# A hybrid block: paired delta-rule recurrent heads, gated mixing, output projection

A Trainium2 kernel in Tile, and a series of changes to it. Each change is traced through the code, then its result is given.

Weights stream through `prefetch` and are split into high and low parts. TensorE projects them with tokens held in SBUF as steps of the generator `flow`, which `fill` and `until` interleave with the other work. For each pair of heads `prepare` builds decays, masked products `gt` and transposes, `invert` solves the triangular blocks of two pairs, and the operands are stashed in the DRAM tiles `opd`. `recur` then loads one chunk of all pairs at a time and carries the state through nine chunks, after which the mixed result is projected, added to the tokens and normalised. TensorE follows the order of the text, Tile orders data between engines and slots, and `later` with `run_pending` decides where delayed transfers stand in the text.

## The inputs

The reference program's inputs, by name, type and shape:

~~~text
x: float32 [1, 512, 2048]
meta_tokens: float32 [16, 2048]
norm_in_g: float32 [1, 2048]
w_in: float32 [1, 2048, 8320]
mu_shift: float32 [1, 4224]
w0: float32 [1, 1024]
w_lora_up: float32 [1, 64, 1024]
a0: float32 [1, 1024]
a_lora_up: float32 [1, 64, 1024]
k_k: float32 [1, 1024]
k_a: float32 [1, 1024]
r_k: float32 [1, 16, 64]
lnx_g: float32 [1, 1024]
lnx_b: float32 [1, 1024]
conv_w: float32 [1, 3, 1024]
w_out: float32 [1, 2048, 2048]
norm_f_g: float32 [2048]
~~~

## The kernel

This version passes the check below. Parts that the changes do not touch are left out, as marked.

~~~python
from contextlib import ExitStack, nullcontext
import numpy as np
import concourse.bass as bass
import concourse.tile as tile
from concourse import mybir
from concourse._compat import with_exitstack
F32 = mybir.dt.float32
F32R = mybir.dt.float32r
I32 = mybir.dt.int32
AF = mybir.ActivationFunctionType
ALU = mybir.AluOpType
AX = mybir.AxisListType
PSUM = bass.MemoryType.PSUM
DRAM = bass.MemoryType.DRAM
P = 128
DM = 2048
KT = DM // P
SEQ = 512
META = 16
L = SEQ + META
CH = 64
NCH = SEQ // CH + 1
LP = NCH * CH
NPAIR = 8
ALPHA = -0.3032653298563167
RMS_EPS = 1e-6
LNX_EPS = 64e-5
C_ID, C_GM, C_BM, C_HS, C_ON = 0, 128, 384, 512, 514
C_N = 515
V_NG, V_MU, V_W0, V_A0, V_KK, V_KA, V_LG, V_LB, V_RK, V_CW = 0, 16, 49, 57, 65, 73, 81, 89, 97, 105
V_N = 129
BLK = CH * 16 + 16
OPW = 10 * CH
O_AR, O_G, O_UV, O_B = 0, 128, 384, 512
SCR = NCH * 8 * BLK + 64
FW = dict(
    evac=34, start=1062, lora=2200, gram=8000, gram_b=13500, gram2=5500, misc=2000, v=2000, vt=1000, solve=24500, solve_first=30000,
    tr=3200, lev=3000, cp=4200, out=1500, begin=20100, p=2900, u=2900, s=5200, last=3700, mix=2600,
)
AHEAD, WEIGHTS = 6000, 3000
SLOT, XROW, OUT_AT = 1152, 640, 112
def _constants():
    c = np.zeros((P, C_N), np.float32)
    c[:, C_ID : C_ID + P] = np.eye(P)
    s = np.arange(CH)[:, None]
    t = np.arange(CH)[None, :]
    strict = (s < t).astype(np.float32)
    incl = (s <= t).astype(np.float32)
    u = np.concatenate([-strict, incl], 1)
    v = np.concatenate([strict, incl], 1)
    gm = np.zeros((P, 2, P), np.float32)
    gm[:CH, 0], gm[CH:, 0] = v, u
    gm[:CH, 1], gm[CH:, 1] = u, v
    c[:, C_GM : C_GM + 256] = gm.reshape(P, 256)
    head = (np.arange(P) // CH)[:, None]
    c[:, C_BM : C_BM + P] = head != (np.arange(P) // CH)[None, :]
    c[:, C_HS : C_HS + 2] = head != np.arange(2)[None, :]
    c[:, C_ON] = 1.0
    m = np.zeros((P, CH), np.int32)
    q = s // 16
# ... lines 61 to 64 left out
def hymba_kernel(ctx: ExitStack, tc: tile.TileContext, xt, xtok, front, w_in, w_out, pv, lup, cst, msk, gf, out):
    nc = tc.nc
    ctx.enter_context(tc.manual_schedule(engines={mybir.EngineType.PE}))
    cp = ctx.enter_context(tc.tile_pool(name="cp", bufs=1))
    dp = ctx.enter_context(tc.tile_pool(name="dp", bufs=2, space=DRAM))
    wp = ctx.enter_context(tc.tile_pool(name="wp", bufs=3))
    pvt = cp.tile([P, V_N], F32, name="pvt")
    mhalf = cp.tile([P, 8], F32, name="mhalf")
    nc.gpsimd.memset(mhalf, -0.5)
    opd = [dp.tile([NCH * P * OPW], F32, tag=f"opd{j}", name=f"opd{j}", bufs=1) for j in range(NPAIR)]
    rbd = [dp.tile([P, SEQ], F32, tag=f"rbd{j}", name=f"rbd{j}", bufs=1) for j in range(NPAIR)]
    gated = [dp.tile([P, SEQ], F32, tag=f"gated{j}", name=f"gated{j}", bufs=1) for j in range(NPAIR)]
    yd = dp.tile([2 * NPAIR * CH, SEQ], F32, tag="yd", name="yd", bufs=1)
    mixd = {j: dp.tile([P, SEQ], F32, tag=f"mixd{j}", name=f"mixd{j}", bufs=1) for j in range(NPAIR, KT)}
    def col(off, i=0):
        return pvt[:, off + i : off + i + 1]
    def rsqrt(y, v):
        nc.gpsimd.tensor_tensor(out=y, in0=v, in1=mhalf[:, 0 : v.shape[1]], op=ALU.pow)
    stream = []
    plan = [("lora", 0), ("k", 0), ("r", 0), ("B", 0), ("v", 0), ("k", 1), ("r", 1), ("v", 1), ("g", 0), ("g", 1)]
    for j in range(0, NPAIR, 2):
        if j:
            plan += [(what, i) for i in (j, j + 1) for what in ("k", "r", "v")] + [("g", j), ("g", j + 1)]
        plan += [(what, j // 2) for what in ("C", "h", "B", "gc") if j or what != "B"]
    plan += [(what, i) for i in range(4, NPAIR) for what in ("C", "h", "B", "gc")]
    tile_of = {"r": 0, "k": 8, "v": 16, "g": 24, "lora": 32, "B": 33, "C": 41, "h": 49, "gc": 57}
# ... lines 91 to 94 left out
    N_IN = len(stream)
    def column(j):
        what = plan[j][0]
        return {"B": 0, "gc": 0, "C": 16}.get(what, 80)
# ... lines 99 to 101 left out
    def slot(name, at):
        t = wp.tile([P, SLOT], F32R, tag="w", name=name, bufs=6)
        return t[:, at : at + 512], t[:, at + 512 : at + 1024]
    def slot_of(q):
        if q >= 2 * N_IN:
            return slot(f"w{q}", OUT_AT)
        n = q // 2
        return slot(f"w{q}", column(n % 4 if n < 8 else n // 2))
    def split_w(q, rq, eng):
        hi, lo = slot_of(q)
        nc.scalar.copy(hi, rq)
        low[q] = eng.tensor_tensor(out=lo, in0=rq, in1=hi.bitcast(F32), op=ALU.subtract).ins
        quarters[q] = (hi, lo)
    def prefetch(upto):
        while state["next"] < min(upto, len(stream) if chain else N_IN):
            j = state["next"]
            raw = chain[j - N_IN] if j >= N_IN else wp.tile([P, 1024], F32, tag="raw", name=f"wr{j}", bufs=3)
            state["dma"] = nc.sync.dma_start(raw, stream[j]).ins
            with tc.high_priority(offset=WEIGHTS):
                for q in range(2):
                    split_w(2 * j + q, raw[:, q * 512 : (q + 1) * 512], nc.gpsimd if q and 10 < j < N_IN else nc.vector)
            state["next"] = j + 1
    keep = ctx.enter_context(tc.tile_pool(name="keep", bufs=1, side="right"))
    ph2 = ExitStack()
    cq = ph2.enter_context(tc.tile_pool(name="cq", bufs=1, side="right", reuse_waits="tile"))
    ph1 = ExitStack()
    xp = ph1.enter_context(tc.tile_pool(name="xp", bufs=1))
    xh = xp.tile([P, KT, XROW], F32R, name="xh")
    xl = xp.tile([P, KT, XROW], F32R, name="xl")
    rs = xp.tile([P, L], F32, name="rs")
    la = cq.tile([P, 2, L], F32R, name="la")
    ones = cq.tile([P, P + 2], F32R, name="ones")
    omm = cq.tile([P, 33], F32, name="omm")
    hv = cq.tile([P, 6, 8], F32, name="hv")
    hl = cp.tile([P, 2, 8], F32, name="hl")
    smask = cq.tile([P, NCH, CH], F32, name="smask")
    cs = cq.tile([P, C_N], F32, name="cs")
    ms = cq.tile([P, CH], I32, name="ms")
    ident = cs[:, C_ID : C_ID + P]
    gmask = cs[:, C_GM : C_GM + 256].rearrange("p (h c) -> p h c", h=2)
    pm = ph1.enter_context(tc.tile_pool(name="pm", bufs=4, space=PSUM))
    pz = ph1.enter_context(tc.tile_pool(name="pz", bufs=2, space=PSUM))
    pi = ph1.enter_context(tc.tile_pool(name="pi", bufs=1, space=PSUM))
    scr_x = [dp.tile([SCR], F32, tag=f"sx{b}", name=f"sx{b}", bufs=1) for b in range(2)]
    tp = ph1.enter_context(tc.tile_pool(name="tp", bufs=1))
    def tr(name, dt=F32):
        return cq.tile([P, LP], dt, tag="tr", name=name, bufs=5)
    def tm(name):
        return tp.tile([P, L], F32, tag="tm", name=name, bufs=3)
    warm = tp.tile([P, 1], F32, name="warm")
    nc.gpsimd.memset(warm, 0.0)
    cold = tp.tile([P, 512], F32, tag="tm", name="cold", bufs=3)
    nc.vector.memset(cold, 0.0)
    pwarm = pi.tile([P, 512], F32, tag="ser", name="pwarm")
    for _ in range(2):
        nc.tensor.matmul(pwarm, cold[:, 0:P], cold, start=True, stop=True)
    accd = cq.tile([P, L], F32, tag="k", name="accd")
    raw = {}
    def view(tag, n):
        dims = {
            "v": [P, LP], "vs": [P, NCH, CH], "ar": [P, NCH, 2, CH], "bk": [P, NCH, 3, CH], "g": [P, SEQ],
            "r0": [P, SEQ], "xT0": [P, NCH, CH], "xT1": [P, NCH, CH], "e1": [P, NCH, CH + 1], "bt": [P, 2, NCH - 1, CH],
        }.get(tag, [P, 2, NCH, P])
        t = cq.tile(dims, F32, tag=tag, name=f"in_{tag}")
        return bass.AP(tensor=t.tensor, offset=t.offset, ap=[list(t.ap[0]), [1, n]])
    def load_x(tag, a, n):
        t = view(tag, n * L)
        nc.sync.dma_start(t.rearrange("p (k l) -> p k l", k=n), xt[:, a : a + n, :])
        for k in range(n):
            raw[a + k] = t[:, k * L : (k + 1) * L]
    def split_x(kt, cols=slice(0, L)):
        gain = ng[:, kt : kt + 1]
        nc.scalar.activation(xh[:, kt, cols], raw[kt][:, cols], AF.Copy, scale=gain)
        return nc.vector.scalar_tensor_tensor(
            out=xl[:, kt, cols], in0=raw[kt][:, cols], scalar=gain, in1=xh[:, kt, cols].bitcast(F32),
            op0=ALU.mult, op1=ALU.subtract,
        ).ins
    def square_x(kt, first=False):
        sq = accd if first else tr(f"sqx{kt}")[:, 0:L]
        nc.scalar.activation(sq, raw[kt], AF.Square)
        if not first:
            nc.vector.tensor_tensor(out=accd, in0=accd, in1=sq, op=ALU.add)
    def load_w(n, tag):
        t = view(tag, 512)
        nc.sync.dma_start(t, stream[n][:, 512:1024])
        return t
    def split_piece(n, a, t):
        hi, lo = quarters[2 * n]
        cols = slice(a, a + t.shape[1])
        nc.scalar.copy(hi[:, cols], t)
        nc.vector.tensor_tensor(out=lo[:, cols], in0=t, in1=hi[:, cols].bitcast(F32), op=ALU.subtract)
# ... lines 193 to 273 left out
    HALF = SEQ // 2
    FULL = ((0, HALF), (HALF, L))
    TAIL = ((0, HALF), (HALF, SEQ + 2))
    REAL = ((0, SEQ),)
    PLACED = ((0, SEQ, META), (SEQ, SEQ + 2, META - 2), (SEQ + 2, L, 0))
# ... lines 279 to 291 left out
    def banks(ranges, name, pool, tag):
        return [pool.tile([P, b - a], F32, tag=tag, name=f"ps_{name}_{r}") for r, (a, b) in enumerate(ranges)]
    def main(j, ranges, name):
        prefetch(2 * j + 4)
        ps = banks(ranges, name, pm, "main")
        for k4 in range(4):
            if k4 == 1:
                prefetch(2 * j + 5)
            for r in range(len(ranges)):
                yield from steps(ps, ranges, k4, 4 * j + k4, rs_=(r,))
        return ps
    def scaled(ranges, ps, dst, base):
        for (a, b), p in zip(ranges, ps):
            for c, d, t in PLACED:
                c0, d0 = max(a, c), min(b, d)
                if c0 < d0:
                    o = t + c0 - c - base
                    nc.vector.tensor_tensor(
                        out=dst[:, o : o + d0 - c0], in0=p[:, c0 - a : d0 - a], in1=rs[:, c0:d0], op=ALU.mult
                    )
    def shift_full(ps, m, name, dst):
        pr = cq.tile([P, L + 1], F32, tag="pr", name=f"pr_{name}", bufs=2)
# ... lines 314 to 321 left out
    def shift_real(ps, m, name, dst):
        pr = cq.tile([P, L + 1], F32, tag="pr", name=f"pr_{name}", bufs=2)
        scaled(TAIL, ps, pr, 14)
        sh = tm(f"sh_{name}")[:, 0:SEQ]
        nc.scalar.activation(sh, pr[:, 1 : SEQ + 1], AF.Copy, scale=col(V_MU, m))
        nc.vector.scalar_tensor_tensor(
            out=dst, in0=pr[:, 2 : SEQ + 2], scalar=omm[:, m : m + 1], in1=sh, op0=ALU.mult, op1=ALU.add
        )
    def padded(t):
        return (((0, META), t[:, 0:META]), ((META, L), t[:, CH:LP]))
    def gate(g, name):
        th = tm(f"th_{name}")[:, 0:SEQ]
        nc.scalar.activation(th, g, AF.Tanh, scale=0.5)
        nc.vector.scalar_tensor_tensor(out=g, in0=th, scalar=1.0, in1=g, op0=ALU.add, op1=ALU.mult)
# ... lines 336 to 346 left out
    def behind_of(what):
        return tc.issue_after(state.pop(what)) if what in state else nullcontext()
    def use(what, i, ps):
        if what == "lora":
            use_lora(ps)
        elif what in ("k", "v"):
            t = cq.tile([P, LP], F32, tag=what, name=f"{what}{i}")
# ... lines 354 to 356 left out
        elif what in ("r", "g"):
            t = cq.tile([P, SEQ], F32, tag=f"r{i % 2}" if what == "r" else "g", name=f"{what}{i}")
# ... lines 359 to 367 left out
        elif what == "h":
# ... lines 369 to 374 left out
            cv = tp.tile([P, SEQ], F32, tag="cw", name=f"cv{i}")
# ... lines 376 to 383 left out
        elif what == "B":
            b = tm(f"b{i}")[:, 0:SEQ] if i else cq.tile([P, SEQ], F32, name="b0")
# ... lines 386 to 403 left out
    def token_scale_sums():
        pss = pi.tile([P, 8], F32, tag="misc", name="pss")
        for j, (a, b) in enumerate(((0, 128), (128, 256), (256, 384), (384, 512), (512, L))):
            nc.tensor.matmul(pss[0 : b - a, j : j + 1], accd[:, a:b], cs[:, C_ON : C_ON + 1], start=True, stop=True)
        var = tp.tile([P, 3, 8], F32, tag="nv", name="var0")
# ... lines 409 to 413 left out
        yb = cq.tile([P, 5, P], F32, tag="gt0", name="yb")
# ... lines 415 to 418 left out
    def token_scale(yb, part):
        prs = pi.tile([P, 512], F32, tag="misc", name="prs")
        if part == 0:
            for j in range(4):
                nc.tensor.transpose(prs[:, j * P : (j + 1) * P], yb[:, j], ident)
            nc.vector.tensor_copy(rs[:, 0:512], prs)
        else:
            nc.tensor.transpose(prs[:, 0:META], yb[0:META, 4], ident[0:META, 0:META])
            nc.vector.tensor_copy(rs[:, 512:L], prs[:, 0:META])
    def mains():
# ... lines 429 to 431 left out
        pd = [pi.tile([P, SEQ], F32, tag="ser", name="ps_B0")]
# ... lines 433 to 472 left out
    def later(ns, fn):
        pending.append((clock[0] + ns, fn))
        pending.sort(key=lambda e: e[0])
    def run_pending(upto):
        while pending and pending[0][0] <= upto:
            fn = pending.pop(0)[1]
            with tc.issue_after(state["dma"]):
                fn()
    def step():
        t = next(flow, None)
        if t is None:
            run_pending(float("inf"))
        else:
            clock[0] += t
            run_pending(clock[0])
        return t
    def fill(ns):
        while ns > 0:
            seen = len(ready)
            t = step()
            if t is None:
                return
            ns -= t
            if len(ready) > seen:
                ns += FW["evac"]
    def until(*key):
        while key not in ready:
            step()
    def low_rank(i, j, up, w0, name, pad):
# ... lines 502 to 504 left out
        for a, b in ((0, 272), (272, L)):
            z = pz.tile([P, b - a], F32, tag="tz", name=f"{name}_{a}")
# ... lines 507 to 516 left out
    def ahead():
        return tc.high_priority(offset=AHEAD)
    def c3(t):
        return t.rearrange("p (c s) -> p c s", s=CH)
    def lora_up(i):
        raw = cq.tile([P, 2, P], F32, tag="lur", name=f"lur{i}")
        hi = cq.tile([P, 2, P], F32R, tag="luh", name=f"luh{i}")
        lo = cq.tile([P, 2, P], F32R, tag="lul", name=f"lul{i}")
        nc.sync.dma_start(raw, lup[i])
        nc.scalar.copy(hi, raw)
        nc.vector.tensor_tensor(out=lo, in0=raw, in1=hi.bitcast(F32), op=ALU.subtract)
        return hi, lo
    def split(t, name, n):
        hi = tr(f"{name}_h", F32R)[:, 0:n]
        lo = tr(f"{name}_l", F32R)[:, 0:n]
        nc.scalar.copy(hi, t)
        nc.vector.tensor_tensor(out=lo, in0=t, in1=hi.bitcast(F32), op=ALU.subtract)
        return hi, lo
    heads = [(h, slice(64 * h, 64 * h + 64), slice(64 - 64 * h, 128 - 64 * h)) for h in range(2)]
    place = [(i % 2) * 4 + i // 2 for i in range(NPAIR)]
    dd = keep.tile([P, NCH, NPAIR], F32, name="dd")
    def spot(i, row, rows_n, c0, cn, step, o, n):
        d = opd[i]
        return bass.AP(
            tensor=d.tensor, offset=d.offset + (c0 * P + row) * OPW + o, ap=[[OPW, rows_n], [step * P * OPW, cn], [1, n]]
        )
    def stash(i, src, o, n, row=0, rows_n=P, c0=0, cn=NCH, step=1):
        nc.sync.dma_start(spot(i, row, rows_n, c0, cn, step, o, n), src)
    def behind(dst, src):
        with tc.issue_after(state["dma"]):
            nc.sync.dma_start(dst, src)
    def stash_later(ns, *a):
        later(ns, lambda: stash(*a))
    def prepare(i):
        p = i % 2
        until("k", i)
        k = got["k", i]
        ar = cq.tile([P, NCH, 2, CH], F32, tag="ar", name=f"ar{i}")
        bk = cq.tile([P, NCH, 3, CH], F32, tag="bk", name=f"bk{i}")
        e1 = cq.tile([P, NCH, CH + 1], F32, tag="e1", name=f"e1{i}")
        up = lora_up(i)
        fill(FW["start"] if i else 6700)
        tz = low_rank(i, 0, up, hv[:, 0, i : i + 1], f"tz{i}", -1.0)
        ta = low_rank(i, 1, up, hv[:, 1, i : i + 1], f"ta{i}", 0.0)
        nc.gpsimd.tensor_scalar(out=tz, in0=tz, scalar1=1.0, scalar2=None, op0=ALU.add)
        cc = tr(f"cc{i}")
        nc.vector.tensor_tensor_scan(cc, smask.rearrange("p c s -> p (c s)"), tz, 0.0, op0=ALU.mult, op1=ALU.add)
        nc.gpsimd.memset(e1[:, :, 0:1], 1.0)
        nc.scalar.activation(e1[:, :, 1 : CH + 1], c3(cc), AF.Exp, scale=ALPHA)
        e2 = tr(f"e2{i}")
        nc.scalar.activation(e2, cc, AF.Exp, scale=-ALPHA)
        te = tr(f"te{i}")
        nc.vector.scalar_tensor_tensor(out=te, in0=ta, scalar=1.0, in1=e2, op0=ALU.add, op1=ALU.mult)
        nc.vector.scalar_tensor_tensor(
            out=bk[:, :, 1], in0=c3(k), scalar=hv[:, 2, i : i + 1], in1=c3(te), op0=ALU.mult, op1=ALU.mult
        )
        nc.scalar.copy(bk[0:64, 0 : NCH - 1, 2], bk[64:128, 0 : NCH - 1, 1])
        nc.gpsimd.tensor_scalar(
            out=ta, in0=ta, scalar1=hv[:, 3, i : i + 1], scalar2=hv[:, 4, i : i + 1], op0=ALU.mult, op1=ALU.add
        )
# ... lines 577 to 579 left out
        nc.vector.tensor_tensor(out=ta, in0=ta, in1=k, op=ALU.mult)
        nc.vector.tensor_tensor(out=bk[:, :, 0], in0=c3(ta), in1=c3(e2), op=ALU.mult)
        nc.scalar.copy(bk[64:128, :, 2], bk[64:128, :, 0])
        nc.scalar.copy(bk[64:128, 0 : NCH - 1, 0], bk[0:64, 0 : NCH - 1, 1])
        nc.gpsimd.tensor_copy(dd[:, :, place[i]], e1[:, :, CH])
        nc.gpsimd.memset(ar[:, 0, 1], 0.0)
        until("r", i)
# ... lines 587 to 592 left out
        )
        sq = tr(f"sq{i}")
        nc.scalar.activation(sq, k, AF.Square, scale=col(V_KK, i))
        sqh, sql = split(sq, f"sq{i}", LP)
        rh, rl = split(r, f"rk{i}", SEQ)
        shift = {0: 2000, 1: 2500, 3: -4000}.get(i, 0)
        fill(FW["gram_b" if p else "gram"] + shift)
        gt = cq.tile([P, 2, NCH, P], F32, tag=f"gt{p}", name=f"gt{i}")
        def gram(z, c, c0):
            for h, hs, ho in heads:
                nc.tensor.matmul(
                    z[h][:, c - c0],
                    bk[hs, c, h : h + 2, :].rearrange("p a s -> p (a s)"),
                    ar[hs, c].rearrange("p a s -> p (a s)"),
                    start=True, stop=True,
                )
        def masked(z, c0, c1):
            with ahead():
                for h in range(2):
                    nc.vector.tensor_tensor(
                        out=gt[:, h, c0:c1],
                        in0=z[h],
                        in1=gmask[:, h].unsqueeze(1).to_broadcast([P, c1 - c0, P]),
                        op=ALU.mult,
                    )
        za = [pz.tile([P, 4, P], F32, tag="tz", name=f"g{i}_0_{h}") for h in range(2)]
        zc = [pi.tile([P, 4, P], F32, tag=("misc", "ser")[h], name=f"g{i}_4_{h}") for h in range(2)]
        ze = [pm.tile([P, 1, P], F32, tag="main", name=f"g{i}_8_{h}") for h in range(2)]
        for c in range(NCH):
            gram((za, zc, ze)[c // 4], c, c // 4 * 4)
        masked(za, 0, 4)
        masked(zc, 4, 8)
        masked(ze, 8, 9)
        fill(FW["gram2"] - shift)
        n2 = tr(f"n2{i}")
        zn = [pool.tile([2, 288], F32, tag=t, name=f"n2_{i}_{t}") for pool, t in ((pi, "misc"), (pz, "tz"))]
        zs = ((zn[0], 0, 288), (zn[1], 288, LP))
        for z, a, b in zs:
            nc.tensor.matmul(z, ones[:, P : P + 2], sqh[:, a:b], start=True, stop=False)
            nc.tensor.matmul(z, ones[:, P : P + 2], sql[:, a:b], start=False, stop=True)
        zb = pi.tile([P, SEQ], F32, tag="ser", name=f"zb{i}")
        nc.tensor.matmul(zb, ones[:, 0:P], rh, start=True, stop=False)
        nc.tensor.matmul(zb, ones[:, 0:P], rl, start=False, stop=True)
        with ahead():
            for z, a, b in zs:
                nc.scalar.copy(n2[0:2, a:b], z)
        nc.scalar.copy(r, zb)
        fill(FW["misc"])
        bt = cq.tile([P, NCH - 1, 2, CH // 2, 2], F32, tag="bt", name=f"bt{i}")
        for a in range(2):
            nc.vector.transpose(bt[:, :, :, :, a], bk[:, 0 : NCH - 1, 2 * a].rearrange("p c (t s) -> p c t s", t=2))
        sg = dp.tile([SCR], F32, tag="sg", name=f"sg{i}")
        sn = dp.tile([2 * LP], F32, tag="sn", name=f"sn{i}")
        sx = scr_x[i % 2]
        def rows(t, h):
            return bass.AP(tensor=t.tensor, offset=t.offset + h * 4 * BLK, ap=[[CH, CH], [8 * BLK, NCH], [1, CH]])
        def blocks(t):
            return bass.AP(tensor=t.tensor, offset=t.offset, ap=[[BLK, 8 * NCH], [CH, 16], [1, 16]])
# ... lines 651 to 653 left out
        for h in range(2):
            behind(rows(sg, h), gt[64 * h : 64 * h + 64, 1 - h, :, 0:CH])
        NB = 8 * NCH
        d = cq.tile([NB, 256], F32, tag="d", name=f"d{i}").rearrange("p (s t) -> p s t", t=16)
        stash_later(1500, i, ar.rearrange("p c a s -> p c (a s)"), O_AR, 2 * CH)
        for h, hs, ho in heads:
            stash_later(5500 + 2000 * h, i, gt[:, h], O_G + P * h, P)
        nd = cq.tile([NB, 16], F32, tag="nd", name=f"nd{i}")
        behind(d, blocks(sg))
        behind(nd, sn.rearrange("(p s) -> p s", s=16))
        y = cq.tile([NB, 256], F32, tag="y", name=f"y{i}").rearrange("p (s t) -> p s t", t=16)
        nc.gpsimd.memset(y, 0.0)
        nc.vector.tensor_scalar(out=nd, in0=nd, scalar1=1e-24, scalar2=None, op0=ALU.max)
        nc.vector.reciprocal(nd, nd)
        yf = y.rearrange("p s t -> p (s t)")
        df = d.rearrange("p s t -> p (s t)")
        prod = tr(f"prod{i}")[0:NB, 0:512]
        tt = cq.tile([NB, 64], F32, tag="tt", name=f"tt{i}")
        nc.vector.tensor_copy(yf[:, 0:256:17], nd)
        nc.vector.tensor_tensor(out=tt[:, 0:8], in0=df[:, 1:256:34], in1=nd[:, 0:16:2], op=ALU.mult)
        nc.vector.tensor_tensor(out=yf[:, 1:256:34], in0=tt[:, 0:8], in1=nd[:, 1:16:2], op=ALU.mult)
        def sub(x, r0, c0, dims):
            return bass.AP(tensor=x.tensor, offset=x.offset + r0 * 16 + c0, ap=[list(x.ap[0])] + dims)
# ... lines 677 to 697 left out
        xT = cq.tile([P, NCH, CH], F32, tag=f"xT{p}", name=f"xT{i}")
        xo = cq.tile([P, 4, CH], F32, tag=f"xo{p}", name=f"xo{i}")
        def load_inverse():
            for h in range(2):
                nc.sync.dma_start(xT[64 * h : 64 * h + 64], rows(sx, h))
                nc.sync.dma_start(
                    xo[64 - 64 * h : 128 - 64 * h],
                    bass.AP(
                        tensor=sx.tensor, offset=sx.offset + (8 + 4 * h) * BLK,
                        ap=[[CH, CH], [16 * BLK, 4], [1, CH]],
                    ),
                )
        later((22500 if i == 1 else 20500) if p else 29000, lambda: nc.sync.dma_start(blocks(sx), y))
        later((24500 if i == 1 else 22500) if p else 33000, load_inverse)
        for h, hs, ho in heads:
            for b in range(2):
                for t in range(2):
                    stash_later(
                        9000 + 900 * (4 * h + 2 * b + t), i, bt[64 * h + 32 * b : 64 * h + 32 * b + 32, :, t].rearrange("p c s a -> p c (s a)"),
                        O_B + 64 * b, 64, 64 * h + 32 * t, 32, 0, NCH - 1,
                    )
        until("v", i)
        v = got["v", i]
        nc.vector.tensor_tensor(out=r, in0=r, in1=v[:, CH:LP], op=ALU.mult)
        later(12500, lambda: nc.sync.dma_start(rbd[i], r))
        fill(FW["v"])
        vs = cq.tile([P, NCH, CH], F32, tag="vs", name=f"vs{i}")
        nc.vector.transpose(vs.rearrange("p c s -> p (c s)"), v)
        for b in range(4):
            for t in range(2):
                stash_later(
                    14000 + 1000 * (2 * b + t), i, vs[32 * b : 32 * b + 32, :, 32 * t : 32 * t + 32],
                    O_UV + CH * (1 - b // 2) + 32 * (b % 2), 32,
                    64 * (1 - b // 2) + 32 * t, 32,
                )
        fill(FW["vt"])
        return dict(gt=gt, xT=xT, xo=xo, i=i)
    def invert(two):
        first = two[0]["i"]
        both = range(2)
        fill(FW["solve"] + 2400 * (first == 2) if first else FW["solve_first"] + 1100)
        run_pending(float("inf"))
        def wide(name):
            return tr(name)[:, 0 : 8 * CH].rearrange("p (q k s) -> p q k s", q=2, s=CH)
        xn = [tr(f"xn{t['i']}") for t in two]
        with ahead():
            for q in both:
                state["turned"] = nc.vector.transpose(
                    xn[q][:, CH:LP], two[q]["xT"][:, 1:NCH].rearrange("p c s -> p (c s)")
                ).ins
        fill(FW["tr"])
        z = [pz.tile([P, 2, 4, CH], F32, tag="tz", name=f"t{first}_{e}") for e in range(2)]
# ... lines 750 to 762 left out
        z = [pz.tile([P, 2, 4, CH], F32, tag="tz", name=f"z{first}_{e}") for e in range(2)]
        for q in both:
            xT, xo = two[q]["xT"], two[q]["xo"]
            for k in range(4):
                for h, hs, ho in heads:
                    nc.tensor.matmul(z[0][hs, q, k], ts_[0][hs, q, k], xT[hs, 2 * k + 2], start=True, stop=True)
                for h, hs, ho in heads:
                    nc.tensor.matmul(z[1][hs, q, k], ts_[1][ho, q, k], xo[ho, k], start=True, stop=True)
        quads = [(h, slice(64 * h, 64 * h + 32), slice(64 * h + 32, 64 * h + 64)) for h in range(2)]
        other = [slice(96, 128), slice(32, 64)]
        xn = [tr(f"xm{t['i']}") for t in two]
        with ahead():
            for q in both:
                xT, xo = two[q]["xT"], two[q]["xo"]
                for e in range(2):
                    nc.vector.copy_predicated(
                        xT[:, 2 - e : NCH : 2], ms.unsqueeze(1).to_broadcast([P, 4, CH]), z[e][:, q]
                    )
                nc.vector.transpose(xn[q][:, CH:LP], xT[:, 1:NCH].rearrange("p c s -> p (c s)"))
            for q in both:
                xT, xo = two[q]["xT"], two[q]["xo"]
                for h, lo, hi in quads:
                    nc.vector.tensor_copy(xo[other[h], :, 32:CH], xT[hi, 1 : NCH - 1 : 2, 32:CH])
        fill(FW["cp"])
        fill(FW["tr"])
        z = [pz.tile([P, 2, 4, 32], F32, tag="tz", name=f"t2{first}_{e}") for e in range(2)]
        for q in both:
            for k in range(4):
                for e, c in ((0, 2 * k + 2), (1, 2 * k + 1)):
                    for h, lo, hi in quads:
                        nc.tensor.matmul(
                            z[e][other[h] if e else hi, q, k], two[q]["gt"][lo, 1 - h, c, 32:CH],
                            xn[q][lo, c * CH : c * CH + 32], start=True, stop=True,
                        )
        ts_ = [wide(f"tm{first}_{e}") for e in range(2)]
        with ahead():
            for e in range(2):
                for h, lo, hi in quads:
                    nc.scalar.copy(ts_[e][hi, :, :, 0:32], z[e][hi])
        fill(FW["lev"])
        z = [pz.tile([P, 2, 4, 32], F32, tag="tz", name=f"z2{first}_{e}") for e in range(2)]
        for q in both:
            xT, xo = two[q]["xT"], two[q]["xo"]
            for k in range(4):
                for h, lo, hi in quads:
                    nc.tensor.matmul(
                        z[0][lo, q, k], ts_[0][hi, q, k, 0:32], xT[hi, 2 * k + 2, 32:CH], start=True, stop=True
                    )
                for h, lo, hi in quads:
                    nc.tensor.matmul(
                        z[1][lo, q, k], ts_[1][other[h], q, k, 0:32], xo[other[h], k, 32:CH], start=True, stop=True
                    )
        for q in both:
            for e in range(2):
                for h, lo, hi in quads:
                    nc.vector.tensor_copy(two[q]["xT"][lo, 2 - e : NCH : 2, 32:CH], z[e][lo, q])
        def put_inverse():
            for t in two:
                e = t["i"] % 2
                for h, hs, ho in heads:
                    stash(t["i"], t["xT"][ho], O_UV + CH * (h if e else 1 - h), CH, 64 * (1 - h if e else h), 64)
        later(5500, put_inverse)
        fill(FW["out"] if first < NPAIR - 2 else FW["begin"])
    def load_chunk(ch, c, pairs, ops):
        n = OPW if c < NCH - 1 else O_B
        if (c, 0) not in ops:
            for e in range(2):
                ops[c, e] = ch.tile([P, 4, OPW], F32, tag=f"ct{e}", name=f"ct{e}_{c}", bufs=2)
        for i in pairs:
            nc.sync.dma_start(ops[c, i % 2][:, i // 2, 0:n], spot(i, 0, P, c, 1, 1, 0, n))
    def recur(ch):
        ops = {}
        load_chunk(ch, 0, range(NPAIR), ops)
        load_chunk(ch, 1, range(NPAIR), ops)
        st = None
        pairs = [(k, e) for k in range(4) for e in range(2)]
        for c in range(NCH):
            last = c == NCH - 1
            ct = [ops[c, e] for e in range(2)]
            z = [pz.tile([P, 2, 4, CH], F32, tag="tz", name=f"rz{c}_{e}") for e in range(2)]
            def uv(e, k, rows, h):
                return ct[e][rows, k, O_UV + CH * h : O_UV + CH * h + CH]
            for k in range(4):
                for part in range(0 if c else 1, 2):
                    for e in range(2):
                        for h, hs, ho in heads:
                            o = O_G + P * h if part else O_AR
                            nc.tensor.matmul(
                                z[e][ho if e else hs, 0, k], ct[e][hs, k, o : o + CH],
                                uv(e, k, hs, h) if part else st[hs, 4 * e + k],
                                start=(part == 0 or c == 0), stop=(part == 1),
                            )
            pn = ch.tile([P, 2, 4, CH], F32, tag="pn", name=f"pn{c}", bufs=2)
            with ahead():
                for e in range(2):
                    nc.scalar.activation(pn[:, e], z[e][:, 0], AF.Copy, scale=-1.0)
            if c and not last:
                load_chunk(ch, c + 1, range(4, NPAIR), ops)
            fill(FW["p"])
            for k, e in pairs:
                for h, hs, ho in heads:
                    m = ho if e else hs
                    nc.tensor.matmul(
                        z[1 - e][ho, 1, k], uv(e, k, m, h if e else 1 - h), pn[m, e, k], start=True, stop=True
                    )
            if c:
                for k, e in pairs:
                    for h, hs, ho in heads:
                        nc.tensor.matmul(
                            z[1 - e][hs if e else ho, 0, k], ct[e][hs, k, O_AR + CH : O_AR + P], st[hs, 4 * e + k],
                            start=True, stop=True,
                        )
            with ahead():
                for e in range(2):
                    for h, hs, ho in heads:
                        y = ct[e][ho, :, O_UV + CH * h : O_UV + CH * h + CH]
                        if e:
                            nc.vector.tensor_copy(y, z[1 - e][ho, 1])
                        else:
                            nc.scalar.copy(y, z[1 - e][ho, 1])
            if c:
                ya = ch.tile([P, NPAIR, CH], F32, tag="ya", name=f"ya{c}", bufs=2)
                for e in range(2):
                    nc.scalar.copy(ya[:, 4 * e : 4 * e + 4], z[1 - e][:, 0])
                zy = pi.tile([P, NPAIR, CH], F32, tag="ser", name=f"zy{c}")
            fill(FW["u"])
            if not last:
                zs = pi.tile([P, NPAIR, CH], F32, tag="misc", name=f"zs{c}")
# ... lines 891 to 906 left out
            if not last:
                new = ch.tile([P, NPAIR, CH], F32, tag="st", name=f"st{c}", bufs=2)
# ... lines 909 to 917 left out
    def norm(ch, z, ya, c):
        nv = ch.tile([P, 4, NPAIR], F32, tag="nv", name=f"nv{c}", bufs=2)
        yc = ch.tile([P, NPAIR, CH], F32, tag="yc", name=f"yc{c}", bufs=2)
        yt = ch.tile([P, NPAIR * CH], F32, tag="yt", name=f"yt{c}", bufs=2)
        def spread(j):
            return nv[:, j].unsqueeze(2).to_broadcast([P, NPAIR, CH])
# ... lines 924 to 951 left out
    with tc.tile_pool(name="ch", bufs=1, side="right", reuse_waits="tile") as ch:
        recur(ch)
    pp = ctx.enter_context(tc.tile_pool(name="pp", bufs=1, side="right", reuse_waits="tile"))
    mix = [pp.tile([P, 4, SEQ], F32, tag=f"R{m}", name=f"mix{m}") for m in range(4)]
# ... lines 956 to 959 left out
    gp = pt.enter_context(tc.tile_pool(name="gp", bufs=1, side="right", reuse_waits="tile"))
    parts = {}
    HT = SEQ // 2
    T0, T1 = slice(0, HT), slice(HT, SEQ)
    def split_mix(j):
        n = HT if j < NPAIR else SEQ
        parts[j] = [pp.tile([P, n], F32R, name=f"m{a}{j}") for a in range(2)]
        mh, ml = parts[j]
        raw = mix[j // 4][:, j % 4]
        if j < NPAIR:
            rb = gp.tile([P, SEQ], F32, tag="rb", name=f"rb{j}", bufs=3)
            gg = gp.tile([P, SEQ], F32, tag="gg", name=f"gg{j}", bufs=3)
# ... lines 972 to 985 left out
    def quarter(k, tk, q):
        return mix[2 * k + q][:, :, tk]
    def sums(q, which=range(4)):
        a11, a21, a12, a22 = quarter(0, T0, q), quarter(0, T1, q), quarter(1, T0, q), quarter(1, T1, q)
        for n in which:
            if n < 2:
                o, x = ((a22, a22), (a21, a11))[n]
                nc.vector.tensor_tensor(out=o, in0=x, in1=a21, op=ALU.subtract)
            else:
                o, x = ((a11, a22), (a12, a11))[n - 2]
                nc.vector.scalar_tensor_tensor(out=o, in0=x, scalar=-1.0, in1=o, op0=ALU.mult, op1=ALU.subtract)
# ... lines 997 to 1005 left out
    px = ctx.enter_context(tc.tile_pool(name="px", bufs=1, side="right", reuse_waits="tile"))
    def new_chain(half, g):
        return (px if g < 3 else pw).tile([P, 1024], F32, tag=f"X{g}", name=f"x{half}{g}")
# ... lines 1009 to 1014 left out
    def rows_of(half, k, col, g):
        return w_out[2 * half + col, 4 * k + g]
    def request(half, k, col, g):
        t = wp.tile([P, 1024], F32, tag="raw", name=f"wo{half}{k}{col}{g}", bufs=3)
        state["dma"] = nc.sync.dma_start(t, rows_of(half, k, col, g)).ins
        straight[half, k, col, g] = t
# ... lines 1021 to 1026 left out
    pw = ctx.enter_context(tc.tile_pool(name="pw", bufs=1, reuse_waits="tile"))
    po = ctx.enter_context(tc.tile_pool(name="po", bufs=8, space=PSUM, reuse_waits="tile"))
    ssq = pw.tile([P, 92], F32, name="ssq")[:, 0:20].rearrange("p (a b) -> p a b", b=5)
    fv = pw.tile([P, 4, 3], F32, name="fv")
    sform = {
        (f, q): [pw.tile([P, 4, HT], F32R, tag=f"{f}{q}{a}", name=f"{f}{q}{a}") for a in range(2)]
        for q in range(2) for f in forms
    }
    xa = [pw.tile([P, 1024], F32, name=f"xa{t}") for t in range(4)]
    def split_form(f, q):
        k, tk = forms[f]
        x = mix[k + q][:, :, tk]
        hi, lo = sform[f, q]
        nc.scalar.copy(hi, x)
        nc.vector.tensor_tensor(out=lo, in0=x, in1=hi.bitcast(F32), op=ALU.subtract)
    LEFT = {"M1": 0, "M2": T0, "M7": "S3", "Q6": "S5", "P5": "S1", "P4": T1, "M3": "S4"}
    def block(half):
        return [(half, prod, g) for g in range(4) for prod in ("P5", "M7", "M3", "Q6")]
# ... lines 1045 to 1047 left out
    U = {unit: u for u, unit in enumerate(units)}
    right = {}
    def left(prod, jj, part, s):
        w = LEFT[prod]
        tk = slice(s * P, (s + 1) * P)
        if isinstance(w, str):
            return sform[w, jj // 4][part][:, jj % 4, tk]
        if w == 0:
            return parts[jj][part][:, tk]
        return parts[NPAIR + jj][part][:, w][:, tk]
    def begin_chain(half, g):
        if half or g == 3:
            chain[g] = new_chain(half, g)
        nc.sync.dma_start(chain[g], rows_of(half, 0, 0, g))
    def add_by_transfer(half, k, col, g):
        nc.gpsimd.dma_start(chain[g], rows_of(half, k, col, g), accum_op=ALU.add)
    def add(t, *block):
        x, y = straight[block], t()
        nc.vector.tensor_tensor(out=y, in0=y, in1=x, op=ALU.add)
    def split_unit(unit, t, home=None):
        for q in range(2):
            rq = t()[:, q * 512 : (q + 1) * 512]
# ... lines 1070 to 1076 left out
    def here(t, n):
        return xa[t][:, n * 512 : (n + 1) * 512] if n < 2 else xb[n - 2][:, t]
    def onto(t, n, ps, op):
        h = here(t, n)
        nc.vector.tensor_tensor(out=h, in0=h, in1=ps, op=op)
    def squares(t, n, part=None):
        o = slice(0, 512) if part is None else slice(256 * part, 256 * part + 256)
        sq = pw.tile([P, 512], F32, tag="sqj", name=f"sqj{n}_{t}_{part}")
        j = (0, 1, 3, 2)[n] + (part or 0)
        nc.scalar.activation(sq[:, o], here(t, n)[:, o], AF.Square, scale=DM**-0.5, accum_out=ssq[:, t, j : j + 1])
    def gain(t, n, eng, o=slice(0, 512)):
        h = here(t, n)[:, o]
        eng.tensor_tensor(out=h, in0=h, in1=gfb[:, n * 512 : (n + 1) * 512][:, o], op=ALU.mult)
# ... lines 1090 to 1100 left out
    def close(half, prod, z):
        n = 2 * half
        if prod == "M1":
            shared[:] = [pw.tile([P, 512], F32, tag=f"sh{s}", name=f"sh{half}{s}") for s in range(2)]
# ... lines 1105 to 1130 left out
    def at(u, fn, *args):
        calls.setdefault(max(u, -1), []).append((fn, args))
    def load_xa(t):
        behind(xa[t], xtok[t * P : (t + 1) * P, 0:1024])
    xb, gfs = [], []
    def load_xb(m):
        xb.append(pp.tile([P, 4, 512], F32, tag=f"R{2 + m}", name=f"xb{m}"))
        c = 1024 + 512 * m
        behind(xb[m], xtok[:, c : c + 512].rearrange("(t p) c -> p t c", p=P))
    def load_gain():
        gfs.append(pp.tile([P, 4, 512], F32, tag="R0", name="gfb").rearrange("p a b -> p (a b)"))
        behind(gfs[0], gf.partition_broadcast(P))
    def gain(t, n, eng, o=slice(0, 512)):
        h = here(t, n)[:, o]
        eng.tensor_tensor(out=h, in0=h, in1=gfs[0][:, n * 512 : (n + 1) * 512][:, o], op=ALU.mult)
    plain = {}
    def fetch_home(pair):
        t = pp.tile([P, 4, 512], F32, tag="R1", name=f"plain{pair}").rearrange("p a b -> p (a b)")
        for g in (2 * pair, 2 * pair + 1):
            plain[g] = t[:, g % 2 * 1024 : g % 2 * 1024 + 1024]
            behind(plain[g], rows_of(1, 1, 0, g))
    def load_home(g):
        f = ("S1", "S3", "S4", "S5")[g]
        tiles = [
            pw.tile([P, 4, HT], F32R, tag=f"{f}0{a}", name=f"home{g}{a}").rearrange("p a b -> p (a b)") for a in range(2)
# ... lines 1156 to 1160 left out
    def passing(*block):
        return lambda: straight[block]
    def chained(g):
        return lambda: chain[g]
# ... lines 1165 to 1205 left out
    LATE = {"M1": 2, "M7": 2, "M3": 2, "Q6": 3}
    z = {}
    for u, unit in enumerate(units):
# ... lines 1209 to 1213 left out
        if g == 0:
            z[prod] = [po.tile([P, 512], F32, tag="o", name=f"{prod}{half}{s}") for s in range(2)]
# ... lines 1216 to 1222 left out
    def row_part(t, n):
        w = fv[:, t, 0:1]
        nc.vector.tensor_reduce(out=w, in_=ssq[:, t, 0:n], op=ALU.add, axis=AX.X)
        nc.vector.tensor_scalar(out=w, in0=w, scalar1=RMS_EPS, scalar2=None, op0=ALU.add)
    scales = {}
    def row_scale(t, n, eng=nc.gpsimd):
        f = fv[:, t]
        w, v, r = f[:, 0:1], f[:, 1:2], f[:, 2:3]
        eng.tensor_scalar(out=v, in0=ssq[:, t, n : n + 1], scalar1=w, scalar2=None, op0=ALU.add)
        rsqrt(r, v)
        scales[t] = r
# ... lines 1234 to 1255 left out
    with tc.manual_schedule(engines={mybir.EngineType.DVE, mybir.EngineType.Activation, mybir.EngineType.Pool}):
        end = po.tile([P, 512], F32, tag="o", name="end")
# ... lines 1258 to 1271 left out
        ends = [po.tile([P, 256], F32, tag="o", name=f"end{part}") for part in range(2)]
# ... lines 1273 to 1291 left out
def _layout(i):
# ... lines 1293 to 1303 left out
    def cols(a):
        return np.asarray(a).reshape(-1, P).T
    def swapped(a, first, last):
        a = np.array(cols(a))
        a[:, first:last] = np.roll(a[:, first:last], CH, 0)
        return a
# ... lines 1310 to 1328 left out
def kernel(**inputs):
# ... lines 1330 to 1333 left out
    for name, a in _layout(inputs).items():
        a = np.ascontiguousarray(a)
        arrays[f"in_{name}_dram"] = a
        args.append(
            nc.dram_tensor(f"in_{name}_dram", a.shape, mybir.dt.from_np(a.dtype), kind="ExternalInput").ap()
        )
    args.append(nc.dram_tensor("out_0_dram", (SEQ, DM), F32, kind="ExternalOutput").ap())
# ... lines 1341 to 1345 left out
~~~

## The check

Each version is built for the chip and then run in the instruction-level simulator with its race detector on. The run must end, and the outputs must be finite and agree with the reference within bounds. A version can fail by a data race (a PSUM bank conflict among them), a semaphore race, a deadlock, NaN or inf, wrong values, a read of memory that it has not written, or a refusal by the build. The simulator fills memory that was never written with NaN and refuses most reads of bytes that still belong to an earlier tile. Tile gives a tile its slot at its first write; tiles of one tag take their slots in the order in which the code first writes them, while other ready work may be reordered; a deadlock over slots is found when the kernel is built.

## Change 1, to the kernel above

~~~diff
--- before.py
+++ after.py
@@ -35,7 +35,7 @@
 SCR = NCH * 8 * BLK + 64
 FW = dict(
     evac=34, start=1062, lora=2200, gram=8000, gram_b=13500, gram2=5500, misc=2000, v=2000, vt=1000, solve=24500, solve_first=30000,
-    tr=3200, lev=3000, cp=4200, out=1500, begin=20100, p=2900, u=2900, s=5200, last=3700, mix=2600,
+    tr=3200, lev=3000, cp=4200, out=1500, begin=20300, p=2900, u=2900, s=4800, last=3700, mix=2600,
 )
 AHEAD, WEIGHTS = 6000, 3000
 SLOT, XROW, OUT_AT = 1152, 640, 112
@@ -570,7 +570,6 @@
         nc.vector.scalar_tensor_tensor(
             out=bk[:, :, 1], in0=c3(k), scalar=hv[:, 2, i : i + 1], in1=c3(te), op0=ALU.mult, op1=ALU.mult
         )
-        nc.scalar.copy(bk[0:64, 0 : NCH - 1, 2], bk[64:128, 0 : NCH - 1, 1])
         nc.gpsimd.tensor_scalar(
             out=ta, in0=ta, scalar1=hv[:, 3, i : i + 1], scalar2=hv[:, 4, i : i + 1], op0=ALU.mult, op1=ALU.add
         )
@@ -580,7 +579,6 @@
         nc.vector.tensor_tensor(out=ta, in0=ta, in1=k, op=ALU.mult)
         nc.vector.tensor_tensor(out=bk[:, :, 0], in0=c3(ta), in1=c3(e2), op=ALU.mult)
         nc.scalar.copy(bk[64:128, :, 2], bk[64:128, :, 0])
-        nc.scalar.copy(bk[64:128, 0 : NCH - 1, 0], bk[0:64, 0 : NCH - 1, 1])
         nc.gpsimd.tensor_copy(dd[:, :, place[i]], e1[:, :, CH])
         nc.gpsimd.memset(ar[:, 0, 1], 0.0)
         until("r", i)
@@ -620,10 +618,9 @@
         ze = [pm.tile([P, 1, P], F32, tag="main", name=f"g{i}_8_{h}") for h in range(2)]
         for c in range(NCH):
             gram((za, zc, ze)[c // 4], c, c // 4 * 4)
-        masked(za, 0, 4)
-        masked(zc, 4, 8)
-        masked(ze, 8, 9)
-        fill(FW["gram2"] - shift)
+        for z, a, b in ((ze, 8, 9), (za, 0, 4), (zc, 4, 8)) if i == 2 else ((za, 0, 4), (zc, 4, 8), (ze, 8, 9)):
+            masked(z, a, b)
+        fill(FW["gram2"] - shift + 1300 * (i == 1) + 2000 * (i == 3))
         n2 = tr(f"n2{i}")
         zn = [pool.tile([2, 288], F32, tag=t, name=f"n2_{i}_{t}") for pool, t in ((pi, "misc"), (pz, "tz"))]
         zs = ((zn[0], 0, 288), (zn[1], 288, LP))
@@ -639,6 +636,8 @@
         nc.scalar.copy(r, zb)
         fill(FW["misc"])
         bt = cq.tile([P, NCH - 1, 2, CH // 2, 2], F32, tag="bt", name=f"bt{i}")
+        nc.scalar.copy(bk[0:64, 0 : NCH - 1, 2], bk[64:128, 0 : NCH - 1, 1])
+        nc.scalar.copy(bk[64:128, 0 : NCH - 1, 0], bk[0:64, 0 : NCH - 1, 1])
         for a in range(2):
             nc.vector.transpose(bt[:, :, :, :, a], bk[:, 0 : NCH - 1, 2 * a].rearrange("p c (t s) -> p c t s", t=2))
         sg = dp.tile([SCR], F32, tag="sg", name=f"sg{i}")
@@ -657,7 +656,7 @@
         d = cq.tile([NB, 256], F32, tag="d", name=f"d{i}").rearrange("p (s t) -> p s t", t=16)
         stash_later(1500, i, ar.rearrange("p c a s -> p c (a s)"), O_AR, 2 * CH)
         for h, hs, ho in heads:
-            stash_later(5500 + 2000 * h, i, gt[:, h], O_G + P * h, P)
+            stash_later(9500 + 2500 * h, i, gt[:, h], O_G + P * h, P)
         nd = cq.tile([NB, 16], F32, tag="nd", name=f"nd{i}")
         behind(d, blocks(sg))
         behind(nd, sn.rearrange("(p s) -> p s", s=16))
@@ -713,7 +712,7 @@
             for b in range(2):
                 for t in range(2):
                     stash_later(
-                        9000 + 900 * (4 * h + 2 * b + t), i, bt[64 * h + 32 * b : 64 * h + 32 * b + 32, :, t].rearrange("p c s a -> p c (s a)"),
+                        10000 + 900 * (4 * h + 2 * b + t), i, bt[64 * h + 32 * b : 64 * h + 32 * b + 32, :, t].rearrange("p c s a -> p c (s a)"),
                         O_B + 64 * b, 64, 64 * h + 32 * t, 32, 0, NCH - 1,
                     )
         until("v", i)
@@ -824,12 +823,12 @@
         later(5500, put_inverse)
         fill(FW["out"] if first < NPAIR - 2 else FW["begin"])
     def load_chunk(ch, c, pairs, ops):
-        n = OPW if c < NCH - 1 else O_B
+        a, b = 0 if c else O_G, OPW if c < NCH - 1 else O_B
         if (c, 0) not in ops:
             for e in range(2):
                 ops[c, e] = ch.tile([P, 4, OPW], F32, tag=f"ct{e}", name=f"ct{e}_{c}", bufs=2)
         for i in pairs:
-            nc.sync.dma_start(ops[c, i % 2][:, i // 2, 0:n], spot(i, 0, P, c, 1, 1, 0, n))
+            nc.sync.dma_start(ops[c, i % 2][:, i // 2, a:b], spot(i, 0, P, c, 1, 1, a, b - a))
     def recur(ch):
         ops = {}
         load_chunk(ch, 0, range(NPAIR), ops)
~~~

The two half-crossing `bk` copies move to just before the `bt` transposes, chunk 0 loads no columns below `O_G`, and the mask order for pair 2, several fills and stash delays change. Two things are to be checked: whether `gram` reads no part of `bk` that the moved copies write, and whether `recur` reads nothing below `O_G` of the chunk-0 `ct` tiles.

`gram` takes `bk[hs, c, h : h + 2, :]`: rows 0-63 of slots 0 and 1 for h = 0, rows 64-127 of slots 1 and 2 for h = 1. The moved copies write `bk[0:64, 0 : NCH - 1, 2]` and `bk[64:128, 0 : NCH - 1, 0]`, which are neither. Their source, slot 1, is already complete, and `nc.scalar.copy(bk[64:128, :, 2], bk[64:128, :, 0])` still precedes the overwrite of upper slot 0. The `bt` transposes follow in the text, so Tile holds them behind the copies.

`load_chunk` now moves columns 128 to 639 of chunk 0, with equal bounds on both sides. At c = 0 `range(0 if c else 1, 2)` skips the `O_AR` product, and the one with `O_AR + CH : O_AR + P` stands under `if c:`. In the lines printed, chunk 0 is used from `O_G` = 128 upward.

The masks write disjoint chunks of `gt` from separate PSUM tiles, so their order is free. The longest `bt` delay is 16300, against fills of at least 2000 + 1000 + 1062 + 8000 + 5500 + 2000 = 19562 before the next `bt`; the longest `gt` delay, 12000, falls within them too. `begin` at 20300 still exceeds the 5500 of `put_inverse`, and a shorter `s` leaves its steps to the next fill.

Verdict: it passes the check.

Result: the version passed the check.

## Change 2, on top of change 1

~~~diff
--- before.py
+++ after.py
@@ -593,7 +593,7 @@
         nc.scalar.activation(sq, k, AF.Square, scale=col(V_KK, i))
         sqh, sql = split(sq, f"sq{i}", LP)
         rh, rl = split(r, f"rk{i}", SEQ)
-        shift = {0: 2000, 1: 2500, 3: -4000}.get(i, 0)
+        shift = {0: 2000, 1: 2500, 3: 6000}.get(i, 0)
         fill(FW["gram_b" if p else "gram"] + shift)
         gt = cq.tile([P, 2, NCH, P], F32, tag=f"gt{p}", name=f"gt{i}")
         def gram(z, c, c0):
@@ -636,8 +636,6 @@
         nc.scalar.copy(r, zb)
         fill(FW["misc"])
         bt = cq.tile([P, NCH - 1, 2, CH // 2, 2], F32, tag="bt", name=f"bt{i}")
-        nc.scalar.copy(bk[0:64, 0 : NCH - 1, 2], bk[64:128, 0 : NCH - 1, 1])
-        nc.scalar.copy(bk[64:128, 0 : NCH - 1, 0], bk[0:64, 0 : NCH - 1, 1])
         for a in range(2):
             nc.vector.transpose(bt[:, :, :, :, a], bk[:, 0 : NCH - 1, 2 * a].rearrange("p c (t s) -> p c t s", t=2))
         sg = dp.tile([SCR], F32, tag="sg", name=f"sg{i}")
~~~

The two scalar copies that carry `bk` slot 1 across the partition halves are removed, and pair 3's `shift` goes from -4000 to 6000. Two things are to be checked: whether every part of `bk` slots 0 and 2 that the `bt` transposes read has been written with the intended head's values, and whether pair 3's delayed stashes still read live tiles under the new fills.

`bt` is filled from `bk[:, 0 : NCH - 1, 2 * a]`: a = 0 reads slot 0, a = 1 reads slot 2, each on 128 partitions of chunks 0-7. Slot 0 is written in full from `c3(ta)` and `c3(e2)`, but slot 2 now gets only `bk[64:128, :, 2]`; a removed copy filled rows 0-63. Tag `bk` has one slot, and `view` makes a startup tile under that same tag. For pair 0, rows 0-63 of slot 2 are therefore still that tile's bytes, and the transpose with a = 1 reads them.

The other removed copy is a second fault: upper slot 0 keeps head 1's product in place of head 0's slot 1. Those bytes are written, so it could show only in the output, after the refused read.

Pair 3's fills around `gram` become 19500 and 1500, where the version it starts from has 9500 and 11500; both sum to 21000. The `bt` stash delays end at 16300, within the 19562 or more before the next `bt`. That place holds, but pair 0 stops at its own transposes.

Verdict: it reads memory that it has not written, or goes out of bounds.

Result: the version read memory that it had not written, or went out of bounds.

~~~text
RuntimeError: Attempt to read data for sbuf tensor bk0_756 (id: 89) accessed memory that's potentially conflicting with
  - in_bk_149 (line 165, id: 28)
~~~

## Change 3, to the kernel above

~~~diff
--- before.py
+++ after.py
@@ -35,7 +35,7 @@
 SCR = NCH * 8 * BLK + 64
 FW = dict(
     evac=34, start=1062, lora=2200, gram=8000, gram_b=13500, gram2=5500, misc=2000, v=2000, vt=1000, solve=24500, solve_first=30000,
-    tr=3200, lev=3000, cp=4200, out=1500, begin=20100, p=2900, u=2900, s=5200, last=3700, mix=2600,
+    tr=3200, lev=3000, cp=4200, out=1500, begin=19500, p=2900, u=2900, s=5200, last=3700, mix=2600,
 )
 AHEAD, WEIGHTS = 6000, 3000
 SLOT, XROW, OUT_AT = 1152, 640, 112
@@ -49,12 +49,12 @@
     u = np.concatenate([-strict, incl], 1)
     v = np.concatenate([strict, incl], 1)
     gm = np.zeros((P, 2, P), np.float32)
-    gm[:CH, 0], gm[CH:, 0] = v, u
-    gm[:CH, 1], gm[CH:, 1] = u, v
+    gm[:CH, 0], gm[CH:, 0] = u, v
+    gm[:CH, 1], gm[CH:, 1] = v, u
     c[:, C_GM : C_GM + 256] = gm.reshape(P, 256)
     head = (np.arange(P) // CH)[:, None]
     c[:, C_BM : C_BM + P] = head != (np.arange(P) // CH)[None, :]
-    c[:, C_HS : C_HS + 2] = head != np.arange(2)[None, :]
+    c[:, C_HS : C_HS + 2] = head == np.arange(2)[None, :]
     c[:, C_ON] = 1.0
     m = np.zeros((P, CH), np.int32)
     q = s // 16
~~~

The host constants swap masks `u` and `v` between the partition halves in `gm`, `C_HS` becomes an equality, and `begin` drops to 19500. Two things are to be checked: whether each half of `gmask` has the sign that the `bk` slot behind those rows of `gt` needs, and whether the `C_HS` columns order the head sums as the consumers of `sn` expect.

Rows of `gt` follow `bk[hs, c, h : h + 2, :]`. For h = 0 rows 0-63 come from slot 0 and rows 64-127 from slot 1; for h = 1 they come from slot 1 and from slot 2, the copy of slot 0. `sg` takes `gt[64 * h : 64 * h + 64, 1 - h, :, 0:CH]`, slot 1 both times, and the `O_G` operand of `recur` is rows `hs` of head h, slot 0. Slot 1 had `-strict` and slot 0 `strict`; now they are exchanged.

The off-diagonal term in `yf[:, 1:256:34]` changes sign while the diagonal `nd` does not, so a different matrix is inverted. In `recur` the `O_G` product is negated while the state product added to it in PSUM is not, and `scale=-1.0` acts on their sum.

`C_HS` column 0 marked head 1 and now marks head 0. Half 0 of `sg` still holds head 1, from `gt[0:64, 1]`, so the heads trade norms: a second fault. Both faults read written, finite data and show together, as wrong values in the output.

Verdict: it gives wrong values.

Result: the version gave wrong values.

~~~text
output 0 (1, 512, 2048): relative error 4.132e-01 (under 2e-2 is asked for); farthest at (0, 242, 935): -0.793168842792511 for 1.8460508584976196
~~~

## Change 4, on top of change 1

~~~diff
--- before.py
+++ after.py
@@ -593,7 +593,7 @@
         nc.scalar.activation(sq, k, AF.Square, scale=col(V_KK, i))
         sqh, sql = split(sq, f"sq{i}", LP)
         rh, rl = split(r, f"rk{i}", SEQ)
-        shift = {0: 2000, 1: 2500, 3: -4000}.get(i, 0)
+        shift = {0: 2000, 1: 2500, 3: 6000}.get(i, 0)
         fill(FW["gram_b" if p else "gram"] + shift)
         gt = cq.tile([P, 2, NCH, P], F32, tag=f"gt{p}", name=f"gt{i}")
         def gram(z, c, c0):
@@ -712,7 +712,7 @@
             for b in range(2):
                 for t in range(2):
                     stash_later(
-                        10000 + 900 * (4 * h + 2 * b + t), i, bt[64 * h + 32 * b : 64 * h + 32 * b + 32, :, t].rearrange("p c s a -> p c (s a)"),
+                        9000 + 900 * (4 * h + 2 * b + t), i, bt[64 * h + 32 * b : 64 * h + 32 * b + 32, :, t].rearrange("p c s a -> p c (s a)"),
                         O_B + 64 * b, 64, 64 * h + 32 * t, 32, 0, NCH - 1,
                     )
         until("v", i)
~~~

Pair 3's `shift` goes from -4000 to 6000, moving fill time from after its `gram` to before it, and the `bt` stashes are queued 1000 earlier. Two things are to be checked: whether each pending stash of `bt` is issued before the next pair's `bt` takes the slot, and whether the PSUM tiles of `gram` get their slots at the new place in PE order.

The eight `bt` stashes have delays from 9000 to 9000 + 900 * 7 = 15300. `fill` steps `flow`, and each step advances `clock[0]` and calls `run_pending`; when `flow` is empty, everything pending runs. From pair 2's `bt` stashes to pair 3's `bt` the fills are at least 2000, 1000, 1062, 13500 + 6000, 5500 - 6000 + 2000 and 2000, in sum 27062. From pair 3 to pair 4 they are at least 2000 + 1000 + 1062 + 8000 + 5500 + 2000 = 19562. Both exceed 15300, so each stash stands in the text before the next `bt`.

The fills around pair 3's `gram` were 9500 and 11500 and are now 19500 and 1500, again 21000. `za` takes the two `tz` slots after `low_rank` has returned. `zc` takes `misc` and `ser`, whose holders in the previous pair, `zn[0]` and `zb`, are emptied by that pair's `nc.scalar.copy` lines. `ze` takes two of four `main` slots, and `banks` holds at most two for a projection under way. Each slot waits on work earlier in PE order, so no circle closes.

Verdict: it passes the check.

Result: the version passed the check.

## Change 5, to the kernel above

This one passes the check and is taken as given; later changes start from it.

~~~diff
--- before.py
+++ after.py
@@ -35,7 +35,7 @@
 SCR = NCH * 8 * BLK + 64
 FW = dict(
     evac=34, start=1062, lora=2200, gram=8000, gram_b=13500, gram2=5500, misc=2000, v=2000, vt=1000, solve=24500, solve_first=30000,
-    tr=3200, lev=3000, cp=4200, out=1500, begin=20100, p=2900, u=2900, s=5200, last=3700, mix=2600,
+    tr=3200, lev=3000, cp=4200, out=1500, begin=19500, p=2900, u=2900, s=5200, last=3700, mix=2600,
 )
 AHEAD, WEIGHTS = 6000, 3000
 SLOT, XROW, OUT_AT = 1152, 640, 112
~~~

## Change 6, on top of change 5

~~~diff
--- before.py
+++ after.py
@@ -791,7 +791,7 @@
                 for e, c in ((0, 2 * k + 2), (1, 2 * k + 1)):
                     for h, lo, hi in quads:
                         nc.tensor.matmul(
-                            z[e][other[h] if e else hi, q, k], two[q]["gt"][lo, 1 - h, c, 32:CH],
+                            z[e][other[h] if e else hi, q, k], two[q]["gt"][lo, h, c, 32:CH],
                             xn[q][lo, c * CH : c * CH + 32], start=True, stop=True,
                         )
         ts_ = [wide(f"tm{first}_{e}") for e in range(2)]
@@ -820,7 +820,8 @@
             for t in two:
                 e = t["i"] % 2
                 for h, hs, ho in heads:
-                    stash(t["i"], t["xT"][ho], O_UV + CH * (h if e else 1 - h), CH, 64 * (1 - h if e else h), 64)
+                    q = 1 - h if e else h
+                    stash(t["i"], t["xT"][hs], O_UV + CH * q, CH, 64 * q, 64)
         later(5500, put_inverse)
         fill(FW["out"] if first < NPAIR - 2 else FW["begin"])
     def load_chunk(ch, c, pairs, ops):
@@ -846,11 +847,13 @@
                 for part in range(0 if c else 1, 2):
                     for e in range(2):
                         for h, hs, ho in heads:
-                            o = O_G + P * h if part else O_AR
+                            if part:
+                                o = O_G + P * h
+                                w, x = ct[e][ho, k, o : o + CH], uv(e, k, ho, h)
+                            else:
+                                w, x = ct[e][hs, k, O_AR : O_AR + CH], st[hs, 4 * e + k]
                             nc.tensor.matmul(
-                                z[e][ho if e else hs, 0, k], ct[e][hs, k, o : o + CH],
-                                uv(e, k, hs, h) if part else st[hs, 4 * e + k],
-                                start=(part == 0 or c == 0), stop=(part == 1),
+                                z[e][ho if e else hs, 0, k], w, x, start=(part == 0 or c == 0), stop=(part == 1)
                             )
             pn = ch.tile([P, 2, 4, CH], F32, tag="pn", name=f"pn{c}", bufs=2)
             with ahead():
~~~

The last `invert` level reads `gt` at head `h`, `put_inverse` stashes `xT[hs]` into column block `q`, and `recur` takes its `O_G` and `O_UV` operands from `ho`. Two things are to be checked: whether `gt[lo, h]` holds the block whose inverse `xT[lo]` carries, and whether the `O_UV` blocks of `put_inverse` stay apart from those stashed from `vs`.

Half h of `sg` comes from `gt[64 * h : 64 * h + 64, 1 - h, :, 0:CH]`, and `load_inverse` returns that half as `xT[64 * h : 64 * h + 64]`. So `xT[lo]` belongs to index 1 - h, the rows of `bk` slot 1, while `gt[lo, h]` holds rows of slot 0. That is a fault, but the operand is written and finite; it would surface only when outputs are compared.

The `vs` stashes write row half `1 - b // 2` at column block `1 - b // 2`: blocks (0, 0) and (1, 1). `put_inverse` now uses row `64 * q` and column `CH * q`, and q takes 0 and 1 for either parity, so it lands on the same two blocks and overwrites them. Blocks (0, 1) and (1, 0), its targets in the version it starts from, lose their writer.

`recur` opens with `load_chunk(ch, 0, range(NPAIR), ops)`, whose `spot` spans 128 rows and columns 0 to 639. For pair 0 this reads two 64 x 64 blocks of never-written DRAM, which the simulator holds as NaN, before any matmul of `recur`.

Verdict: it produces NaN or inf.

Result: the version produced NaN or inf.

~~~text
NonfiniteError: opd0_68 has 8192 nan elements, 10%
~~~
